# A change to a kernel

A Trainium2 kernel in Tile. Each change is traced through the code before it is run; then its result is given, and at the end why.

## The inputs

From the reference program:

~~~python
D_MODEL = 1024
BATCH = 1
SEQ = 1024
DEPTH = 1
N_META = 16
GRID_W = 64
BRANCH_W = D_MODEL // 2
D_MIX = 3 * BRANCH_W
NORM_EPS = 1e-6
NA_HD = 64
NA_HEADS = BRANCH_W // NA_HD
WIN_R = 8
WIN_C = 16
GLA_HEADS = 4
GLA_DV = BRANCH_W // GLA_HEADS
GLA_DK = GLA_DV // 2
GLA_KW = GLA_HEADS * GLA_DK
GLA_LR = 16
GLA_NORMALIZER = 16.0
GLA_CHUNK = 64
GLA_NORM_EPS = 1e-5
RW_N = 64
RW_HEADS = BRANCH_W // RW_N
RW_W_LORA = 64
RW_A_LORA = 64
RW_V_LORA = 32
RW_GN_EPS = 64e-5
CONV_W = 3
NA_COLS = 4 * BRANCH_W
GLA_COLS = 2 * GLA_KW + 2 * BRANCH_W + 2 * GLA_LR
RW_SHIFT_COLS = 3 * BRANCH_W + 2 * RW_W_LORA + 2 * RW_A_LORA
RW_COLS = RW_SHIFT_COLS + BRANCH_W
P_IN = NA_COLS + GLA_COLS + RW_COLS
kernel_name = 'hymba_na_gla_rwkv7_bidir_encoder'
_first_inputs = setup_inputs
_narrow_inputs = setup_inputs
~~~

The reference program's inputs, by name, type and shape:

~~~text
x: float32 [1, 1024, 1024]
meta: float32 [16, 1024]
norm_g: float32 [1, 1024]
w_in: float32 [1, 1024, 5920]
w_out: float32 [1, 1536, 1024]
na_rpb: float32 [1, 8, 15, 31]
gla_g_up: float32 [1, 2, 16, 256]
gla_g_b: float32 [1, 2, 256]
gla_norm_g: float32 [1, 128]
rw_conv: float32 [1, 3, 1792]
rw_w0: float32 [1, 2, 512]
rw_w_up: float32 [1, 2, 64, 512]
rw_a0: float32 [1, 2, 512]
rw_a_up: float32 [1, 2, 64, 512]
rw_k_k: float32 [1, 512]
rw_k_a: float32 [1, 512]
rw_r_k: float32 [1, 512]
rw_ln_g: float32 [1, 512]
rw_ln_b: float32 [1, 512]
rw_v0: float32 [0, 512]
rw_v_down: float32 [0, 512, 32]
rw_v_up: float32 [0, 32, 512]
final_norm_g: float32 [1024]
~~~

## The kernel

This version passes the check below. Parts that the changes do not touch are left out, as marked.

~~~python
from contextlib import ExitStack
import numpy as np
import concourse.bass as bass
from concourse import mybir
# ... lines 5 to 10 stand in the diff
T = 1024
NM = 16
L = T + NM
LP = 1088
PAD = LP - L
C = 64
NCH = LP // C
P_IN = 5920
NEG = -1.0e30
KAPPA = float(0.5 * np.exp(-0.5))
FULL = ((0, 348), (348, 694), (694, 1040))
GRID = ((16, 528), (528, 1040))
NAB = 2048
GQ, GK, GV, GG, GD = 2048, 2304, 2560, 3072, 3584
RWB = 3616
# ... lines 26 to 30 left out
for _name, _w in (
    ("norm_g", 8), ("gla_gb", 4), ("gla_ng", 1), ("conv", 42), ("w0", 8), ("a0", 8),
    ("k_k", 4), ("k_a", 4), ("r_k", 4), ("ln_g", 4), ("ln_b", 4),
):
    COLS[_name] = (_n, _n + _w)
    _n += _w
NCOLS = _n
def emit(ctx, tc, a, out, tap=lambda *x: None):
    nc = tc.nc
    V, S, G, PE = nc.vector, nc.scalar, nc.gpsimd, nc.tensor
    PS = bass.MemoryType.PSUM
    const = ctx.enter_context(tc.tile_pool(name="const", bufs=1))
    dram = ctx.enter_context(tc.tile_pool(name="dram", bufs=1, space=bass.MemoryType.DRAM))
    ident = const.tile([128, 128], F32, name="ident")
    nc.sync.dma_start(out=ident, in_=a["ident"])
    cols = const.tile([128, NCOLS], F32, name="cols")
    nc.sync.dma_start(out=cols, in_=a["cols"])
# ... lines 48 to 54 stand in the diff
    for i, v in enumerate((1e-6, 1e-5, 64e-5)):
        G.memset(small[:, i:i + 1], v)
# ... lines 57 to 62 stand in the diff
        hp = ph.enter_context(tc.tile_pool(name="hp", bufs=1))
        wp = ph.enter_context(tc.tile_pool(name="wp", bufs=2))
        pp = ph.enter_context(tc.tile_pool(name="pp", bufs=2, space=PS))
        hhi = hp.tile([128, 8, L], F32R, name="hhi")
        hlo = hp.tile([128, 8, L], F32R, name="hlo")
        with tc.tile_pool(name="xp", bufs=1) as xp:
            def rms(xt, n):
                ss = xp.tile([128, 1], F32, name="ss", bufs=4)
                junk = xp.tile([128, D], F32, name="junk", bufs=2)
                S.activation(junk[:n], xt[:n], AF.Square, accum_out=ss[:n])
                sd = xp.tile([128, 1], F32, name="sd", bufs=4)
                S.activation(sd[:n], ss[:n], AF.Sqrt, scale=1.0 / D, bias=small[:n, 0:1])
                rs = xp.tile([128, 1], F32, name="rs", bufs=4)
                V.reciprocal(rs[:n], sd[:n])
                V.tensor_scalar(out=xt[:n], in0=xt[:n], scalar1=rs[:n], scalar2=None, op0=ALU.mult)
# ... lines 78 to 80 left out
            mps = pp.tile([128, 8, 16], F32, name="mps", tag="t")
            for k in range(8):
                PE.transpose(out=mps[:, k, :], in_=mt[:, k * 128:(k + 1) * 128], identity=ident[0:16, 0:16])
            mf = xp.tile([128, 8, 16], F32, name="mf")
            g0 = COLS["norm_g"][0]
            V.tensor_tensor(out=mf, in0=mps, in1=cols[:, g0:g0 + 8, None].broadcast_to([128, 8, 16]), op=ALU.mult)
            S.copy(hhi[:, :, 0:16], mf)
            V.tensor_tensor(out=hlo[:, :, 0:16], in0=mf, in1=hhi[:, :, 0:16].bitcast(F32), op=ALU.subtract)
            for half in range(2):
                xts = []
                for t in range(4):
                    xt = xp.tile([128, D], F32, name="xt", bufs=5)
                    r0 = (half * 4 + t) * 128
# ... lines 94 to 96 left out
                c0 = 16 + half * 512
                for k in range(8):
                    ps = pp.tile([128, 512], F32, name="hps", tag="s" if k % 2 else "t")
                    for t in range(4):
                        PE.transpose(out=ps[:, t * 128:(t + 1) * 128], in_=xts[t][:, k * 128:(k + 1) * 128], identity=ident)
                    S.activation(hhi[:, k, c0:c0 + 512], ps, AF.Copy, scale=col("norm_g", k))
                    V.scalar_tensor_tensor(out=hlo[:, k, c0:c0 + 512], in0=ps, scalar=col("norm_g", k),
                                           in1=hhi[:, k, c0:c0 + 512].bitcast(F32), op0=ALU.mult, op1=ALU.subtract)
        tap("hhi", hhi.bitcast(F32))
        tap("hlo", hlo.bitcast(F32))
        w_v = a["w_in"].rearrange("(k p) c -> p k c", p=128)
        def proj(c0, chunks, evac):
# ... lines 109 to 111 left out
            G.dma_start(out=hi, in_=w_v[:, :, c0:c0 + 128])
            lo = wp.tile([128, 8, 128], F32R, name="wlo")
            G.tensor_tensor(out=lo, in0=raw, in1=hi.bitcast(F32), op=ALU.subtract)
            for (n0, n1) in chunks:
                ps = pp.tile([128, 512], F32, name="pj")
                i = 0
                for k in range(8):
                    for (w, h) in ((hi, hhi), (hi, hlo), (lo, hhi)):
                        PE.matmul(ps[:, 0:n1 - n0], lhsT=w[:, k, :], rhs=h[:, k, n0:n1], start=(i == 0), stop=(i == 23))
                        i += 1
                evac(ps[:, 0:n1 - n0], n0, n1)
        glx = ExitStack()
        gl = glx.enter_context(tc.tile_pool(name="gl", bufs=1, side="right"))
# ... lines 125 to 132 left out
        for pr in range(2):
# ... lines 134 to 155 left out
            for e in range(2):
                h = 2 * pr + e
                G.memset(K2[e][:, 0:PAD], 0.0)
                LG = gl.tile([128, LP], F32, name="LG")
                MN = gl.tile([128, LP], F32, name="MN")
                GB = gl.tile([128, LP], F32, name="GB")
# ... lines 162 to 176 left out
                E1 = LG
                E2 = MN
                S.activation(E1, GB, AF.Exp, scale=1.0 / 16.0)
                S.activation(E2, GB, AF.Exp, scale=-1.0 / 16.0)
                dec = gl.tile([128, NCH], F32, name="dec")
# ... lines 182 to 237 left out
                O = gl.tile([128, T], F32, name="O", tag="vo")
                sq = GB
# ... lines 240 to 250 left out
                    ps = pp.tile([128, 512], F32, name="nps", tag="t")
# ... lines 252 to 265 left out
        def win_evac(dst):
            def f(ps, n0, n1):
                if n0 == 0:
                    S.copy(dst[:, :, 352:368], ps[:, None, 0:16].broadcast_to([128, 4, 16]))
                lo, hi = max(n0, 16), n1
                while lo < hi:
                    t0 = lo - 16
                    r = t0 // 64
                    t1 = min(hi - 16, (r + 1) * 64)
                    base = r * 32 if r < 11 else 368 + (r - 11) * 32
                    nr = 1
                    if t0 == r * 64:
                        last = 11 if r < 11 else 16
                        nr = max(1, min((hi - 16 - t0) // 64, last - r))
                        if (hi - 16 - t0) >= 64:
                            t1 = t0 + nr * 64
                        else:
                            nr = 0
                    else:
                        nr = 0
                    src = ps[:, t0 + 16 - n0:t1 + 16 - n0]
                    for w, cs in enumerate((0, 8, 24, 32)):
                        if nr:
                            o = dst[:, w, base:base + nr * 32].rearrange("p (r c) -> p r c", c=32)
                            i = src.rearrange("p (r c) -> p r c", c=64)[:, :, cs:cs + 32]
                        else:
                            a0, a1 = max(t0 - r * 64, cs), min(t1 - r * 64, cs + 32)
                            if a0 >= a1:
                                continue
                            o = dst[:, w, base + a0 - cs:base + a1 - cs]
                            i = src[:, a0 - (t0 - r * 64):a1 - (t0 - r * 64)]
                        (S.copy if w % 2 else V.tensor_copy)(o, i)
                    lo = t1 + 16
            return f
        WCH = ((0, 400), (400, 720), (720, 1040))
        for p in range(4):
# ... lines 302 to 324 left out
            def ev_g(ps, n0, n1):
                S.activation(th[:, n0 - 16:n1 - 16], ps, AF.Tanh, scale=0.5)
                V.tensor_scalar(out=gh[:, n0 - 16:n1 - 16], in0=ps, scalar1=0.5, scalar2=None, op0=ALU.mult)
            proj(1536 + 128 * p, GRID, ev_g)
            V.scalar_tensor_tensor(out=gh, in0=th, scalar=1.0, in1=gh, op0=ALU.add, op1=ALU.mult)
# ... lines 330 to 332 left out
            for half in range(2):
                lo, n = HALF_LO[half], HALF_N[half]
                for cb in range(4):
                    kind = (0, 1, 1, 2)[cb]
                    rsl = slice(8 * half, 8 * half + 8)
                    csl = slice(16 * cb, 16 * cb + 16)
                    oq = na.tile([128, 128], F32, name="oq", bufs=2)
                    for e in range(2):
                        h = 2 * p + e
                        es = slice(64 * e, 64 * e + 64)
                        sps = pp.tile([128, 512], F32, name="sps", tag="s")
                        PE.matmul(sps[:, 0:n], lhsT=qT[es, (half * 4 + cb) * 128:(half * 4 + cb + 1) * 128], rhs=kW[es, cb, lo:lo + n], start=True, stop=True)
                        bt = na.tile([128, 400], F32, name="bt", bufs=2)
                        nc.sync.dma_start(out=bt[:, 0:n], in_=a["nab"][h, half, kind, :, 0:n])
                        sc = na.tile([128, 400], F32, name="sc", bufs=2)
                        mx = na.tile([128, 1], F32, name="mx", bufs=4)
                        V.tensor_tensor_reduce(out=sc[:, 0:n], in0=sps[:, 0:n], in1=bt[:, 0:n], scale=1.0, scalar=-3.0e38,
                                               op0=ALU.add, op1=ALU.max, accum_out=mx)
# ... lines 351 to 353 left out
                        S.activation(sc[:, 0:n], sc[:, 0:n], AF.Exp, bias=nm, accum_out=sm)
                        rc = na.tile([128, 1], F32, name="rc", bufs=4)
                        V.reciprocal(rc, sm)
                        blocks = (((0, 128, VC[:, cb, 0, es]), (128, 128, VC[:, cb, 1, es]), (256, 112, VC[0:112, cb, 2, es]))
                                  if half == 0 else
                                  ((0, 128, VC[:, cb, 1, es]), (128, 112, VC[0:112, cb, 2, es]), (240, 128, VC[:, cb, 3, es]),
                                   (368, 32, VE[:, cb, es])))
                        tps = pp.tile([128, 4, 128], F32, name="tps", tag="t")
                        pT = na.tile([128, 4, 128], F32, name="pT", bufs=2)
                        for j, (b, m, _) in enumerate(blocks):
                            PE.transpose(out=tps[0:m, j, :], in_=sc[:, b:b + m], identity=ident)
                        full = [j for j, x in enumerate(blocks) if x[1] == 128]
                        for j, (b, m, _) in enumerate(blocks):
                            (S.copy if j % 2 else V.tensor_copy)(pT[0:m, j, :], tps[0:m, j, :])
                        ops = pp.tile([128, 64], F32, name="o_ps", tag="g")
                        for j, (b, m, vv) in enumerate(blocks):
                            PE.matmul(ops, lhsT=pT[0:m, j, :], rhs=vv, start=(j == 0), stop=(j == len(blocks) - 1))
                        V.tensor_scalar(out=oq[:, es], in0=ops, scalar1=rc, scalar2=None, op0=ALU.mult)
                    fps = pp.tile([128, 128], F32, name="fps", tag="g")
                    PE.transpose(out=fps, in_=oq, identity=ident)
                    V.tensor_tensor(out=ov[:, rsl, csl], in0=fps.rearrange("p (r c) -> p r c", c=16), in1=gv[:, rsl, csl], op=ALU.mult)
            nc.sync.dma_start(out=oscr[p], in_=oT)
        glx.close()
        rw = ph.enter_context(tc.tile_pool(name="rw", bufs=2, side="right"))
        for i in (12, 13, 4, 0, 8, 5, 1, 9, 6, 2, 10, 7, 3, 11):
            Z = rw.tile([128, L + 2], F32, name="Z")
            G.memset(Z[:, 0:1], 0.0)
            G.memset(Z[:, L + 1:L + 2], 0.0)
            proj(RWB + 128 * i, FULL, lambda ps, n0, n1: S.copy(Z[:, 1 + n0:1 + n1], ps))
            zt = rw.tile([128, L], F32, name="zt")
            c = COLS["conv"][0] + 3 * i
            V.tensor_scalar(out=zt, in0=Z[:, 1:L + 1], scalar1=cols[:, c + 1:c + 2], scalar2=None, op0=ALU.mult)
            for tp, sl in ((0, slice(0, L)), (2, slice(2, L + 2))):
                V.scalar_tensor_tensor(out=zt, in0=Z[:, sl], scalar=cols[:, c + tp:c + tp + 1], in1=zt, op0=ALU.mult, op1=ALU.add)
# ... lines 388 to 464 stand in the diff
                else:
                    V.tensor_tensor_scan(out=Sd[d][:, 0:C], data0=smask[:, 0:C], data1=Sd[d][:, 0:C], initial=0.0,
                                         op0=ALU.mult, op1=ALU.add)
                    rv = Sd[d][:, C:][:, ::-1]
                    V.tensor_tensor_scan(out=rv, data0=smask[:, 0:T], data1=rv, initial=0.0, op0=ALU.mult, op1=ALU.add)
# ... lines 470 to 491 stand in the diff
                    PE.transpose(out=ps[0:w, j, :], in_=vx[:, k0:k0 + w], identity=ident)
                lo_ = 1 if n0 < 0 else 0
                up_ = min(m, NCH - 1 - n0)
# ... lines 495 to 674 stand in the diff
        pp = ph.enter_context(tc.tile_pool(name="po", bufs=4, space=PS))
        fg = ow.tile([128, D], F32, name="fg")
        nc.sync.dma_start(out=fg, in_=a["fng"].broadcast_to([128, D]))
        whi, wlo = [], []
        for i in range(12):
            raw = op.tile([128, D], F32, name="wr")
            nc.scalar.dma_start(out=raw, in_=a["w_out"][i * 128:(i + 1) * 128, :])
            hi = ow.tile([128, D], F32R, name=f"owh{i}")
            G.dma_start(out=hi, in_=a["w_out"][i * 128:(i + 1) * 128, :])
            lo = ow.tile([128, D], F32R, name=f"owl{i}")
            G.tensor_tensor(out=lo, in0=raw, in1=hi.bitcast(F32), op=ALU.subtract)
            whi.append(hi)
            wlo.append(lo)
        for t in range(8):
            oh = op.tile([128, 12, 128], F32R, name="oh")
# ... lines 690 to 693 left out
            S.copy(oh, orr)
            V.tensor_tensor(out=ol, in0=orr, in1=oh.bitcast(F32), op=ALU.subtract)
# ... lines 696 to 698 left out
            for c0 in (0, 512):
                ps = pp.tile([128, 512], F32, name="ops")
                n = 0
                for i in range(12):
                    for (l, w) in ((oh, whi[i]), (ol, whi[i]), (oh, wlo[i])):
                        PE.matmul(ps, lhsT=l[:, i, :], rhs=w[:, c0:c0 + 512], start=(n == 0), stop=(n == 35))
                        n += 1
                V.tensor_tensor(out=y[:, c0:c0 + 512], in0=ps, in1=xr[:, c0:c0 + 512], op=ALU.add)
            ss = op.tile([128, 1], F32, name="ss")
            S.activation(xr, y, AF.Square, accum_out=ss)
            sd = op.tile([128, 1], F32, name="sd")
            S.activation(sd, ss, AF.Sqrt, scale=1.0 / D, bias=small[:, 0:1])
            rs = op.tile([128, 1], F32, name="rs")
            V.reciprocal(rs, sd)
            V.scalar_tensor_tensor(out=y, in0=y, scalar=rs, in1=fg, op0=ALU.mult, op1=ALU.mult)
            nc.sync.dma_start(out=out[t * 128:(t + 1) * 128, :], in_=y)
def _columns(inputs):
    f = lambda v, n: np.asarray(v, np.float32).reshape(n, 128).T
# ... lines 717 to 731 left out
    for k in ("k_k", "k_a", "r_k", "ln_g", "ln_b"):
        put(k, f(inputs["rw_" + k][0], 4))
    return c
def _bias(rpb):
    rpb = np.asarray(rpb)
    out = np.full((8, 2, 3, 128, 400), NEG, np.float32)
    for half in range(2):
# ... lines 739 to 742 left out
        for kind, (q0, k0) in enumerate(((0, 0), (16, 8), (48, 32))):
            for qr in range(8):
                r = 8 * half + qr
                rs = min(max(r - 4, 0), 8)
                for qc in range(16):
                    c = q0 + qc
                    cs = min(max(c - 8, 0), 48)
# ... lines 750 to 754 left out
def _consts():
# ... lines 756 to 762 left out
    im = np.zeros((128, 7, 2, 64), np.float32)
    for l in range(6):
        m = 1 << l
        same = (s[:, None] // (2 * m)) == (t[None] // (2 * m))
        s1, t1 = (s[:, None] // m) % 2 == 1, (t[None] // m) % 2 == 1
# ... lines 768 to 788 left out
def build(arr, tap=None):
# ... lines 790 to 803 left out
~~~

## The check

Each version is built for the chip and then run in the instruction-level simulator with its race detector on. The run must end, and the outputs must be finite and agree with the reference within bounds. A version can fail by a data race, a semaphore race, a deadlock, NaN or inf, wrong values, a read of memory that it has not written, or a refusal by the build. The simulator fills memory that was never written with NaN and refuses most reads of bytes that still belong to an earlier tile. Tile gives a tile its slot at its first write; tiles of one tag take their slots in the order in which the code first writes them, while other ready work may be reordered; a deadlock over slots is found when the kernel is built.

## Change 1, to the kernel above

~~~diff
--- before.py
+++ after.py
@@ -5,6 +5,7 @@
 F32 = mybir.dt.float32
 F32R = mybir.dt.float32r
 F16 = mybir.dt.float16
+BF16 = mybir.dt.bfloat16
 AF = mybir.ActivationFunctionType
 ALU = mybir.AluOpType
 D = 1024
@@ -48,7 +49,7 @@
     def col(name, i=0):
         c0 = COLS[name][0] + i
         return cols[:, c0:c0 + 1]
-    smask = const.tile([128, LP], F32, name="smask")
+    smask = const.tile([128, LP], BF16, name="smask")
     G.memset(smask, 1.0)
     G.memset(smask.rearrange("p (n c) -> p n c", c=C)[:, :, 0:1], 0.0)
     small = const.tile([128, 4], F32, name="small")
@@ -57,6 +58,13 @@
     oscr = [dram.tile([128, T], F32, name=f"oscr{i}") for i in range(12)]
     zscr = [dram.tile([128, L], F32, name=f"zscr{i}") for i in range(14)]
     gscr = [dram.tile([128, T], F32, name=f"gscr{i}") for i in range(4)]
+    nscr = dram.tile([8, L], F32, name="nscr")
+    rscr = dram.tile([8, L], F32, name="rscr")
+    hones = const.tile([128, 128], F32, name="hones")
+    nc.sync.dma_start(out=hones, in_=a["hones"])
+    hsel = const.tile([128, 2], F32, name="hsel")
+    V.tensor_copy(hsel[:, 0:1], hones[:, 0:1])
+    V.tensor_copy(hsel[:, 1:2], hones[:, 127:128])
     def chunked(t):
         return t.rearrange("p (n c) -> p n c", c=C)
     with ExitStack() as ph:
@@ -388,77 +396,98 @@
             if i == 12:
                 S.activation(zt, zt, AF.Tanh)
             nc.sync.dma_start(out=zscr[i], in_=zt)
+            if 4 <= i < 8:
+                sq = rw.tile([128, L], F32, name="sq", bufs=1)
+                S.activation(sq, zt, AF.Square, scale=col("k_k", i - 4))
+                nr = rw.tile([2, L], F32, name="nr", bufs=1)
+                for (n0, n1) in FULL:
+                    ps = pp.tile([2, 512], F32, name="nps", tag="t")
+                    PE.matmul(ps[:, 0:n1 - n0], lhsT=hsel, rhs=sq[:, n0:n1], start=True, stop=True)
+                    S.copy(nr[:, n0:n1], ps[:, 0:n1 - n0])
+                nc.sync.dma_start(out=nscr[2 * (i - 4):2 * (i - 4) + 2, :], in_=nr)
         for p in range(4):
             zt = rw.tile([128, L], F32, name="zt")
             proj(RWG + 128 * p, GRID, lambda ps, n0, n1: S.copy(zt[:, n0 - 16:n1 - 16], ps))
             nc.sync.dma_start(out=gscr[p], in_=zt[:, 0:T])
     with ExitStack() as ph:
         cp = ph.enter_context(tc.tile_pool(name="cp", bufs=1))
-        pr = ph.enter_context(tc.tile_pool(name="pr", bufs=1))
-        it = ph.enter_context(tc.tile_pool(name="it", bufs=1))
+        pr = ph.enter_context(tc.tile_pool(name="pr", bufs=2))
+        it = ph.enter_context(tc.tile_pool(name="it", bufs=2))
         pp = ph.enter_context(tc.tile_pool(name="pq", bufs=1, space=PS))
+        def mps(shape, name, dt=F32):
+            return pp.tile(shape, dt, name=name, tag="m", bufs=4)
         TW = cp.tile([128, L], F32, name="TW")
         AD = cp.tile([128, L], F32, name="AD")
         nc.sync.dma_start(out=TW, in_=zscr[12])
         nc.sync.dma_start(out=AD, in_=zscr[13])
-        wup = cp.tile([128, 512], F32, name="wup")
-        aup = cp.tile([128, 512], F32, name="aup")
-        nc.sync.dma_start(out=wup, in_=a["w_up"])
-        nc.sync.dma_start(out=aup, in_=a["a_up"])
-        hones = cp.tile([128, 128], F32, name="hones")
-        nc.sync.dma_start(out=hones, in_=a["hones"])
         hmean = cp.tile([128, 128], F32, name="hmean")
         V.tensor_scalar(out=hmean, in0=hones, scalar1=1.0 / 64.0, scalar2=None, op0=ALU.mult)
+        hselT = cp.tile([2, 128], F32, name="hselT")
+        hst = mps([2, 128], "hst")
+        PE.transpose(out=hst, in_=hsel, identity=ident)
+        V.tensor_copy(hselT, hst)
         rmask = cp.tile([128, 2, 128], F32, name="rmask")
         nc.sync.dma_start(out=rmask, in_=a["rmask"])
-        imf = cp.tile([128, 7, 2, C], F32, name="imf")
+        imf = pr.tile([128, 7, 2, C], F32, name="imf", tag="t1", bufs=1)
         nc.sync.dma_start(out=imf, in_=a["imask"])
         im = cp.tile([128, 7, 2, C], F16, name="im")
         V.tensor_copy(im, imf)
-        i32 = imf[:, 6]
-        i16 = im[:, 6]
-        hid = const.tile([128, 128], F16, name="hid")
+        i16 = im[:, 6, 0, :]
+        hid = cp.tile([128, 128], F16, name="hid")
         V.tensor_copy(hid, ident)
-        hc = cp.tile([128, 40], F32, name="hc")
+        hc = cp.tile([128, 32], F32, name="hc")
         w0c, a0c, kkc, kac, rkc = (COLS[k][0] for k in ("w0", "a0", "k_k", "k_a", "r_k"))
         V.tensor_scalar(out=hc[:, 0:16], in0=cols[:, w0c:w0c + 16], scalar1=0.5, scalar2=None, op0=ALU.mult)
         V.tensor_scalar(out=hc[:, 16:20], in0=cols[:, kkc:kkc + 4], scalar1=-1.0, scalar2=None, op0=ALU.mult)
         V.tensor_scalar(out=hc[:, 20:24], in0=cols[:, kac:kac + 4], scalar1=-1.0, scalar2=None, op0=ALU.mult)
         V.tensor_scalar(out=hc[:, 24:28], in0=cols[:, kac:kac + 4], scalar1=-1.0, scalar2=1.0, op0=ALU.mult, op1=ALU.add)
         V.tensor_scalar(out=hc[:, 28:32], in0=cols[:, rkc:rkc + 4], scalar1=0.5, scalar2=None, op0=ALU.mult)
-        for p in range(4):
-            r, k = (pr.tile([128, LP], F32, name=n) for n in ("r", "k"))
-            vx = pr.tile([128, LP + C], F32, name="vx")
+        nt = cp.tile([128, 65], F32, name="nt")
+        nc.sync.dma_start(out=nt, in_=nscr.rearrange("h (q c) -> (h q) c", c=65))
+        S.activation(nt, nt, AF.Sqrt)
+        V.tensor_scalar(out=nt, in0=nt, scalar1=1e-12, scalar2=None, op0=ALU.max)
+        V.reciprocal(nt, nt)
+        nc.sync.dma_start(out=rscr.rearrange("h (q c) -> (h q) c", c=65), in_=nt)
+        SV = [cp.tile([128, NCH, 2, C], F32, name=f"SV{d}") for d in range(2)]
+        dS = [cp.tile([128, 2, C], F32, name=f"dS{d}") for d in range(2)]
+        half = (slice(0, 64), slice(64, 128))
+        def prologue(p):
+            st = {}
+            r = pr.tile([128, LP], F32, name="r")
+            k = pr.tile([128, LP], F32, name="k", bufs=1)
+            vx = pr.tile([128, LP + C], F32, name="vx", bufs=1)
             v = vx[:, C:]
             G.memset(vx[:, 0:C], 0.0)
             for t, i in ((k, 4 + p), (r, p), (v, 8 + p)):
                 G.memset(t[:, 0:PAD], 0.0)
                 nc.sync.dma_start(out=t[:, PAD:], in_=zscr[i])
+            rn = pr.tile([2, L], F32, name="rn", tag="t2", bufs=1)
+            nc.sync.dma_start(out=rn, in_=rscr[2 * p:2 * p + 2, :])
+            kn = pr.tile([128, LP], F32, name="kn")
+            G.memset(kn[:, 0:PAD], 0.0)
+            for (n0, n1) in FULL:
+                ps = mps([128, 512], "np_")
+                PE.matmul(ps[:, 0:n1 - n0], lhsT=hselT, rhs=rn[:, n0:n1], start=True, stop=True)
+                V.scalar_tensor_tensor(out=kn[:, PAD + n0:PAD + n1], in0=k[:, PAD + n0:PAD + n1], scalar=hc[:, 16 + p:17 + p],
+                                       in1=ps[:, 0:n1 - n0], op0=ALU.mult, op1=ALU.mult)
+            wup = pr.tile([128, 128], F32, name="wup", bufs=1)
+            aup = pr.tile([128, 128], F32, name="aup", bufs=1)
+            nc.sync.dma_start(out=wup, in_=a["w_up"][:, p * 128:(p + 1) * 128])
+            nc.sync.dma_start(out=aup, in_=a["a_up"][:, p * 128:(p + 1) * 128])
             Sd = [pr.tile([128, LP], F32, name=f"S{d}") for d in range(2)]
+            bb = [pr.tile([128, LP], F32, name=f"bb{d}") for d in range(2)]
             km = [pr.tile([128, LP], F32, name=f"km{d}") for d in range(2)]
-            bb = [pr.tile([128, LP], F32, name=f"bb{d}") for d in range(2)]
-            kn = pr.tile([128, LP], F32, name="kn")
-            t1 = pr.tile([128, LP], F32, name="t1")
-            S.activation(t1, k, AF.Square, scale=hc[:, 16 + p:17 + p])
-            for (n0, n1) in ((0, 512), (512, 1024), (1024, 1088)):
-                ps = pp.tile([128, 512], F32, name="np_", tag="m", bufs=4)
-                PE.matmul(ps[:, 0:n1 - n0], lhsT=hones, rhs=t1[:, n0:n1], start=True, stop=True)
-                S.activation(kn[:, n0:n1], ps[:, 0:n1 - n0], AF.Sqrt)
-            V.tensor_scalar(out=kn, in0=kn, scalar1=1e-12, scalar2=None, op0=ALU.max)
-            V.reciprocal(kn, kn)
-            V.scalar_tensor_tensor(out=kn, in0=k, scalar=hc[:, 16 + p:17 + p], in1=kn, op0=ALU.mult, op1=ALU.mult)
             for d in range(2):
-                ds_ = slice(64 * d, 64 * d + 64)
                 G.memset(bb[d][:, 0:PAD], 0.0)
+                G.memset(Sd[d][:, 0:PAD], 0.0)
+            for wt, src, dst, h0 in ((wup, TW, Sd, 0), (aup, AD, bb, 8)):
                 for (n0, n1) in FULL:
-                    ps = pp.tile([128, 512], F32, name="wl", tag="m", bufs=4)
-                    PE.matmul(ps[:, 0:n1 - n0], lhsT=wup[ds_, p * 128:p * 128 + 128], rhs=TW[ds_, n0:n1], start=True, stop=True)
-                    S.activation(Sd[d][:, PAD + n0:PAD + n1], ps[:, 0:n1 - n0], AF.Tanh, scale=0.5, bias=hc[:, 2 * p + d:2 * p + d + 1])
-                    ps = pp.tile([128, 512], F32, name="al", tag="m", bufs=4)
-                    PE.matmul(ps[:, 0:n1 - n0], lhsT=aup[ds_, p * 128:p * 128 + 128], rhs=AD[ds_, n0:n1], start=True, stop=True)
-                    S.activation(bb[d][:, PAD + n0:PAD + n1], ps[:, 0:n1 - n0], AF.Tanh, scale=0.5,
-                                 bias=hc[:, 8 + 2 * p + d:8 + 2 * p + d + 1])
-                G.memset(Sd[d][:, 0:PAD], 0.0)
+                    for d in range(2):
+                        ps = mps([128, 512], "wl")
+                        PE.matmul(ps[:, 0:n1 - n0], lhsT=wt[half[d]], rhs=src[half[d], n0:n1], start=True, stop=True)
+                        S.activation(dst[d][:, PAD + n0:PAD + n1], ps[:, 0:n1 - n0], AF.Tanh, scale=0.5,
+                                     bias=hc[:, h0 + 2 * p + d:h0 + 2 * p + d + 1])
+            for d in range(2):
                 V.tensor_scalar(out=Sd[d][:, PAD:], in0=Sd[d][:, PAD:], scalar1=1.0, scalar2=None, op0=ALU.add)
                 if d == 0:
                     V.tensor_tensor_scan(out=Sd[d], data0=smask, data1=Sd[d], initial=0.0, op0=ALU.mult, op1=ALU.add)
@@ -470,22 +499,25 @@
                 V.tensor_scalar(out=bb[d], in0=bb[d], scalar1=-0.5, scalar2=-0.5, op0=ALU.mult, op1=ALU.add)
                 V.tensor_scalar(out=km[d], in0=bb[d], scalar1=hc[:, 20 + p:21 + p], scalar2=hc[:, 24 + p:25 + p],
                                 op0=ALU.mult, op1=ALU.add)
-                V.tensor_tensor(out=km[d], in0=km[d], in1=k, op=ALU.mult)
-                V.tensor_tensor(out=bb[d], in0=bb[d], in1=kn, op=ALU.mult)
-            tap(f"S{p}", Sd[1])
-            tap(f"bb{p}", bb[0])
-            tap(f"km{p}", km[1])
+                G.tensor_tensor(out=km[d], in0=km[d], in1=k, op=ALU.mult)
+                G.tensor_tensor(out=bb[d], in0=bb[d], in1=kn, op=ALU.mult)
+            st.update(r=r, kn=kn, Sd=Sd, bb=bb, km=km)
+            st["vx"] = vx
             bon = pr.tile([128, T], F32, name="bon")
-            V.tensor_tensor(out=bon, in0=km[0][:, C:], in1=km[1][:, C:], op=ALU.add)
+            G.tensor_tensor(out=bon, in0=km[0][:, C:], in1=km[1][:, C:], op=ALU.add)
             V.scalar_tensor_tensor(out=bon, in0=r[:, C:], scalar=hc[:, 28 + p:29 + p], in1=bon, op0=ALU.mult, op1=ALU.mult)
             for c0 in (0, 512):
-                ps = pp.tile([128, 512], F32, name="bn", tag="m", bufs=4)
+                ps = mps([128, 512], "bn")
                 PE.matmul(ps, lhsT=hones, rhs=bon[:, c0:c0 + 512], start=True, stop=True)
                 V.tensor_tensor(out=bon[:, c0:c0 + 512], in0=ps, in1=v[:, C + c0:C + c0 + 512], op=ALU.mult)
-            SV = [pr.tile([128, NCH, 2, C], F32, name=f"SV{d}") for d in range(2)]
+            st["bon"] = bon
+            st["Y"] = pr.tile([128, T], F32, name="Y")
+            return st
+        def vfill(st):
+            vx = st["vx"]
             for n0 in range(-1, NCH, 4):
                 m = min(4, NCH - n0)
-                ps = pp.tile([128, 4, 128], F32, name="vt", tag="m", bufs=4)
+                ps = mps([128, 4, 128], "vt")
                 for j in range(m):
                     k0 = (n0 + j + 1) * C
                     w = min(128, LP + C - k0)
@@ -495,180 +527,196 @@
                 for d in range(2):
                     if up_ > 0:
                         S.copy(SV[d][64:128, n0 + 1:n0 + 1 + up_, 0, :], ps[64:128, 0:up_, 0:C])
-                    V.tensor_copy(SV[d][0:64, n0 + lo_:n0 + m, 1, :], ps[0:64, lo_:m, C:128])
-            dS = [pr.tile([128, 2, C], F32, name=f"dS{d}") for d in range(2)]
+                    S.copy(SV[d][0:64, n0 + lo_:n0 + m, 1, :], ps[0:64, lo_:m, C:128])
             for d in range(2):
                 G.memset(SV[d][0:64, 0, 0, :], 0.0)
                 G.memset(SV[d][64:128, 0, 1, :], 0.0)
-                G.memset(dS[d], 0.0)
-            Y = pr.tile([128, T], F32, name="Y")
-            for j in range(5):
-                ns = 1 if j == 0 else 4
-                ch = ((0, 0) if j == 0 else (4 * j - 3, 17 - 4 * j))
-                E1 = it.tile([128, 2, 4, C + 1], F32, name="E1", bufs=2)
-                E2 = it.tile([128, 2, 4, C], F32, name="E2", bufs=2)
-                BK = it.tile([128, 2, 4, 3, C], F32, name="BK", bufs=2)
-                X = it.tile([128, 2, 4, 2, 128], F32, name="X", bufs=2)
-                B = it.tile([128, 2, 4, 128], F32, name="B", bufs=2)
-                KT = it.tile([128, 2, 4, 2, C], F32, name="KT", bufs=2)
-                for d in range(2):
-                    cs = slice(ch[d], ch[d] + ns)
-                    rev = d == 1 and j > 0
-                    sv = chunked(Sd[d])[:, cs, :]
-                    G.memset(E1[:, d, 0:ns, C:C + 1] if rev else E1[:, d, 0:ns, 0:1], 1.0)
-                    inc = E1[:, d, 0:ns, 0:C] if rev else E1[:, d, 0:ns, 1:C + 1]
-                    exc = E1[:, d, 0:ns, 1:C + 1] if rev else E1[:, d, 0:ns, 0:C]
-                    S.activation(inc, sv, AF.Exp, scale=-KAPPA)
-                    S.activation(E2[:, d, 0:ns], sv, AF.Exp, scale=KAPPA)
+        def prep(st, j):
+            r, kn, Sd, bb, km = (st[n] for n in ("r", "kn", "Sd", "bb", "km"))
+            ns = 1 if j == 0 else 4
+            ch = ((0, 0) if j == 0 else (4 * j - 3, 17 - 4 * j))
+            E1 = it.tile([128, 2, 4, C + 1], F32, name="E1", bufs=1)
+            E2 = it.tile([128, 2, 4, C], F32, name="E2", bufs=1)
+            BK = it.tile([128, 2, 4, 3, C], F32, name="BK", bufs=1)
+            X = it.tile([128, 2, 4, 2, 128], F32, name="X", bufs=3)
+            B = it.tile([128, 2, 4, C], F32, name="B", bufs=3)
+            NT = it.tile([128, 2, 4, C], F32, name="NT", bufs=1)
+            KT = it.tile([128, 2, 4, 2, C], F32, name="KT", bufs=2)
+            dec = it.tile([128, 2, 4], F32, name="dec", bufs=3)
+            for d in range(2):
+                cs = slice(ch[d], ch[d] + ns)
+                rev = d == 1 and j > 0
+                sv = chunked(Sd[d])[:, cs, :]
+                G.memset(E1[:, d, 0:ns, C:C + 1] if rev else E1[:, d, 0:ns, 0:1], 1.0)
+                inc = E1[:, d, 0:ns, 0:C] if rev else E1[:, d, 0:ns, 1:C + 1]
+                exc = E1[:, d, 0:ns, 1:C + 1] if rev else E1[:, d, 0:ns, 0:C]
+                S.activation(inc, sv, AF.Exp, scale=-KAPPA)
+                S.activation(E2[:, d, 0:ns], sv, AF.Exp, scale=KAPPA)
+                G.tensor_copy(dec[:, d, 0:ns], E1[:, d, 0:ns, 0] if rev else E1[:, d, 0:ns, C])
+                for e in range(2):
+                    es = half[e]
+                    G.tensor_tensor(out=BK[es, d, 0:ns, 2 * e, :], in0=chunked(bb[d])[es, cs], in1=E2[es, d, 0:ns], op=ALU.mult)
+                G.tensor_tensor(out=BK[:, d, 0:ns, 1, :], in0=chunked(km[d])[:, cs], in1=E2[:, d, 0:ns], op=ALU.mult)
+                for e in range(2):
+                    es = half[e]
+                    V.tensor_tensor(out=X[es, d, 0:ns, e, 0:C], in0=chunked(kn)[es, cs], in1=exc[es], op=ALU.mult)
+                    V.tensor_tensor(out=X[es, d, 0:ns, e, C:128], in0=chunked(r)[es, cs], in1=inc[es], op=ALU.mult)
+                gps = [mps([128, 4, 128], f"g{e}") for e in range(2)]
+                for s in range(ns):
                     for e in range(2):
-                        es = slice(64 * e, 64 * e + 64)
-                        V.tensor_tensor(out=BK[es, d, 0:ns, 2 * e, :], in0=chunked(bb[d])[es, cs], in1=E2[es, d, 0:ns], op=ALU.mult)
-                    V.tensor_tensor(out=BK[:, d, 0:ns, 1, :], in0=chunked(km[d])[:, cs], in1=E2[:, d, 0:ns], op=ALU.mult)
+                        es = half[e]
+                        PE.matmul(gps[e][:, s, :], lhsT=BK[es, d, s, e:e + 2, :], rhs=X[es, d, s, e, :], start=True, stop=True)
+                mk = 1 if rev else 0
+                for e in range(2):
+                    bs, ks = half[e], half[1 - e]
+                    V.tensor_tensor(out=NT[bs, d, 0:ns, :], in0=gps[e][bs, 0:ns, 0:C],
+                                    in1=rmask[bs, None, mk, 0:C].broadcast_to([64, ns, C]), op=ALU.mult)
+                    V.tensor_tensor(out=B[bs, d, 0:ns, :], in0=gps[e][bs, 0:ns, C:128],
+                                    in1=rmask[bs, None, mk, C:128].broadcast_to([64, ns, C]), op=ALU.mult)
+                    V.tensor_tensor(out=X[ks, d, 0:ns, e, :], in0=gps[e][ks, 0:ns],
+                                    in1=rmask[ks, None, mk, :].broadcast_to([64, ns, 128]), op=ALU.mult)
+                tps = [mps([128, 4, C], f"t{e}") for e in range(2)]
+                for s in range(ns):
                     for e in range(2):
-                        es = slice(64 * e, 64 * e + 64)
-                        V.tensor_tensor(out=X[es, d, 0:ns, e, 0:C], in0=chunked(kn)[es, cs], in1=exc[es], op=ALU.mult)
-                        V.tensor_tensor(out=X[es, d, 0:ns, e, C:128], in0=chunked(r)[es, cs], in1=inc[es], op=ALU.mult)
-                    gps = [pp.tile([128, 4, 128], F32, name=f"g{e}", tag="m", bufs=4) for e in range(2)]
-                    for s in range(ns):
-                        for e in range(2):
-                            es = slice(64 * e, 64 * e + 64)
-                            lh = BK[es, d, s, e:e + 2, :]
-                            PE.matmul(gps[e][:, s, :], lhsT=lh, rhs=X[es, d, s, e, :], start=True, stop=True)
-                    for e in range(2):
-                        bs = slice(64 * e, 64 * e + 64)
-                        ks = slice(64 - 64 * e, 128 - 64 * e)
-                        V.tensor_tensor(out=B[bs, d, 0:ns, :], in0=gps[e][bs, 0:ns], in1=rmask[bs, None, (1 if rev else 0), :].broadcast_to([64, ns, 128]), op=ALU.mult)
-                        V.tensor_tensor(out=X[ks, d, 0:ns, e, :], in0=gps[e][ks, 0:ns], in1=rmask[ks, None, (1 if rev else 0), :].broadcast_to([64, ns, 128]), op=ALU.mult)
-                    tps = [pp.tile([128, 4, C], F32, name=f"t{e}", tag="m", bufs=4) for e in range(2)]
-                    for s in range(ns):
-                        for e in range(2):
-                            es = slice(64 * e, 64 * e + 64)
-                            lh = BK[es, d, s, e:e + 2, :]
-                            PE.transpose(out=tps[e][:, s, :], in_=lh, identity=ident[es, es])
-                    for e in range(2):
-                        S.copy(KT[:, d, 0:ns, e, :], tps[e][:, 0:ns])
-                lvl = slice(0, 1) if j == 0 else slice(0, 2)
-                def msk(l):
-                    return im[:, l, :, None, :].broadcast_to([128, 2, ns, C])
-                def msk0(l):
-                    return im[:, l, 0:1, None, :].broadcast_to([128, 2, ns, C]) if j == 0 else msk(l)
-                NT = B[:, :, 0:ns, 0:C]
-                Nh = it.tile([128, 2, 4, C], F16, name="Nh")[:, :, 0:ns]
-                Nl = it.tile([128, 2, 4, C], F16, name="Nl")[:, :, 0:ns]
-                Ni = it.tile([128, 2, 4, C], F16, name="Ni")[:, :, 0:ns]
-                V.tensor_copy(Nh, NT)
-                V.tensor_tensor(out=Nl, in0=NT, in1=Nh, op=ALU.subtract)
-                V.tensor_tensor(out=Ni, in0=Nh, in1=msk(6), op=ALU.subtract)
-                Xc = it.tile([128, 2, 4, C], F16, name="Xc", bufs=2)[:, :, 0:ns]
-                V.tensor_tensor(out=Xc, in0=Nh, in1=msk0(0), op=ALU.mult)
-                V.tensor_tensor(out=Xc, in0=Xc, in1=msk(6), op=ALU.add)
-                def mm(lh, rh, dst, start=True, stop=True):
-                    for d in range(2):
-                        for s in range(ns):
-                            for e in range(2):
-                                es = slice(64 * e, 64 * e + 64)
-                                PE.matmul(dst[es, d, s, :], lhsT=lh[es, d, s, :], rhs=rh[es, d, s, :], start=start, stop=stop)
-                xps = pp.tile([128, 2, 4, C], F16, name="xps", tag="m", bufs=4)
+                        es = half[e]
+                        PE.transpose(out=tps[e][:, s, :], in_=BK[es, d, s, e:e + 2, :], identity=ident[es, es])
+                for e in range(2):
+                    S.copy(KT[:, d, 0:ns, e, :], tps[e][:, 0:ns])
+            def msk(l):
+                return im[:, l, 0:1, None, :].broadcast_to([128, 2, ns, C]) if j == 0 else im[:, l, :, None, :].broadcast_to([128, 2, ns, C])
+            def h16(name, bufs=2):
+                return it.tile([128, 2, 4, C], F16, name=name, bufs=bufs)[:, :, 0:ns]
+            NT = NT[:, :, 0:ns]
+            Nh, Nl, Ni = h16("Nh"), h16("Nl"), h16("Ni")
+            V.tensor_copy(Nh, NT)
+            V.tensor_tensor(out=Nl, in0=NT, in1=Nh, op=ALU.subtract)
+            V.tensor_tensor(out=Ni, in0=Nh, in1=msk(6), op=ALU.subtract)
+            Xc = h16("Xc", 3)
+            V.tensor_tensor(out=Xc, in0=Nh, in1=msk(0), op=ALU.mult)
+            V.tensor_tensor(out=Xc, in0=Xc, in1=msk(6), op=ALU.add)
+            def each(f):
                 for d in range(2):
                     for s in range(ns):
                         for e in range(2):
-                            es = slice(64 * e, 64 * e + 64)
-                            PE.transpose(out=xps[es, d, s, :], in_=Xc[es, d, s, :], identity=hid[es, es])
-                Tc = it.tile([128, 2, 4, C], F16, name="Tc", bufs=2)[:, :, 0:ns]
-                S.copy(Tc, xps[:, :, 0:ns])
-                for l in range(1, 6):
-                    O = it.tile([128, 2, 4, C], F16, name="O_", bufs=2)[:, :, 0:ns]
-                    V.tensor_tensor(out=O, in0=Nh, in1=msk0(l), op=ALU.mult)
-                    fps = pp.tile([128, 2, 4, C], F32, name="fps", tag="m", bufs=4)
-                    mm(O, Tc, fps)
-                    Fc = it.tile([128, 2, 4, C], F16, name="Fc", bufs=2)[:, :, 0:ns]
-                    V.tensor_tensor(out=Fc, in0=fps[:, :, 0:ns], in1=msk(6), op=ALU.add)
-                    p1 = pp.tile([128, 2, 4, C], F32, name="p1", tag="m", bufs=4)
-                    mm(Xc, Fc, p1)
-                    p2 = pp.tile([128, 2, 4, C], F32, name="p2", tag="m", bufs=4)
-                    mm(Fc, Xc, p2)
-                    Tc = it.tile([128, 2, 4, C], F16, name="Tc", bufs=2)[:, :, 0:ns]
-                    Xc = it.tile([128, 2, 4, C], F16, name="Xc", bufs=2)[:, :, 0:ns]
-                    S.copy(Tc, p1[:, :, 0:ns])
-                    S.copy(Xc, p2[:, :, 0:ns])
-                eps = pp.tile([128, 2, 4, C], F32, name="eps", tag="m", bufs=4)
+                            f(half[e], d, s)
+            def mm(lh, rh, dst, start=True):
+                each(lambda es, d, s: PE.matmul(dst[es, d, s, :], lhsT=lh[es, d, s, :], rhs=rh[es, d, s, :], start=start, stop=True))
+            def eye(dst):
+                if j == 0:
+                    for d in range(2):
+                        PE.matmul(dst[:, d, 0, :], lhsT=hid, rhs=i16, start=(d == 0), stop=False)
+                else:
+                    PE.matmul(dst, lhsT=hid, rhs=i16[:, None, :].broadcast_to([128, 8, C]), start=True, stop=False)
+            xps = mps([128, 2, 4, C], "xps", F16)
+            each(lambda es, d, s: PE.transpose(out=xps[es, d, s, :], in_=Xc[es, d, s, :], identity=hid[es, es]))
+            Tc = h16("Tc", 3)
+            S.copy(Tc, xps[:, :, 0:ns])
+            for l in range(1, 6):
+                O = h16("O_")
+                V.tensor_tensor(out=O, in0=Nh, in1=msk(l), op=ALU.mult)
+                fps = mps([128, 2, 4, C], "fps")
+                eye(fps)
+                mm(O, Tc, fps, False)
+                Fc = h16("Fc")
+                S.copy(Fc, fps[:, :, 0:ns])
+                p1 = mps([128, 2, 4, C], "p1")
+                mm(Xc, Fc, p1)
+                p2 = mps([128, 2, 4, C], "p2")
+                mm(Fc, Xc, p2)
+                Tc, Xc = h16("Tc", 3), h16("Xc", 3)
+                S.copy(Tc, p1[:, :, 0:ns])
+                V.tensor_copy(Xc, p2[:, :, 0:ns])
+            eps = mps([128, 2, 4, C], "eps")
+            eye(eps)
+            mm(Ni, Tc, eps, False)
+            mm(Nl, Tc, eps, False)
+            Ec = h16("Fc")
+            S.copy(Ec, eps[:, :, 0:ns])
+            cps = mps([128, 2, 4, C], "cps")
+            mm(Ec, Xc, cps)
+            TT = it.tile([128, 2, 4, C], F32, name="TT", bufs=2)
+            V.tensor_tensor(out=TT[:, :, 0:ns], in0=cps[:, :, 0:ns], in1=Xc, op=ALU.add)
+            return dict(X=X, B=B, KT=KT, TT=TT, dec=dec, ch=ch, ns=ns)
+        def chain(st, im_, j):
+            X, B, KT, TT, dec_, ch, ns = (im_[n] for n in ("X", "B", "KT", "TT", "dec", "ch", "ns"))
+            Y = st["Y"]
+            for i in range(ns):
                 for d in range(2):
-                    for s in range(ns):
+                    s = ns - 1 - i if (d and j) else i
+                    n = ch[d] + s
+                    nxt = (n - 1 if j else 16) if d else n + 1
+                    sv = SV[d]
+                    dec = dec_[:, d, s:s + 1]
+                    last = j == 4 and i == 3
+                    cps = pp.tile([128, 3, C], F32, name=f"c{d}")
+                    for e in range(2):
+                        PE.matmul(cps[half[e], 0, :], lhsT=X[:, d, s, e, 0:C], rhs=sv[:, n, e, :], start=True, stop=True)
+                    if not last:
                         for e in range(2):
-                            es = slice(64 * e, 64 * e + 64)
-                            PE.matmul(eps[es, d, s, :], lhsT=Ni[es, d, s, :], rhs=Tc[es, d, s, :], start=True, stop=False)
-                            PE.matmul(eps[es, d, s, :], lhsT=Nl[es, d, s, :], rhs=Tc[es, d, s, :], start=False, stop=True)
-                Ec = it.tile([128, 2, 4, C], F16, name="Fc", bufs=2)[:, :, 0:ns]
-                V.tensor_tensor(out=Ec, in0=eps[:, :, 0:ns], in1=msk(6), op=ALU.add)
-                cps = pp.tile([128, 2, 4, C], F32, name="cps", tag="m", bufs=4)
-                mm(Ec, Xc, cps)
-                TT = it.tile([128, 2, 4, C], F32, name="TT", bufs=2)
-                V.tensor_tensor(out=TT[:, :, 0:ns], in0=cps[:, :, 0:ns], in1=Xc, op=ALU.add)
-                tap(f"TT{p}_{j}", TT[:, :, 0:ns])
-                tap(f"B{p}_{j}", B[:, :, 0:ns])
-                for i in range(ns):
-                    for d in range(2):
-                        s = ns - 1 - i if d else i
-                        n = ch[d] + s
-                        nxt = (n - 1 if j else 16) if d else n + 1
-                        sv = SV[d]
-                        rev = d == 1 and j > 0
-                        dec = E1[:, d, s, 0:1] if rev else E1[:, d, s, C:C + 1]
-                        cpz = pp.tile([128, 3, C], F32, name=f"c{d}")
-                        last = (j == 4 and i == 3)
-                        es_ = (slice(0, 64), slice(64, 128))
+                            G.tensor_scalar(out=dS[d][half[e], e, :], in0=sv[half[e], n, e, :], scalar1=dec[half[e]], scalar2=None, op0=ALU.mult)
+                    U = it.tile([128, C], F32, name=f"U{d}")
+                    V.tensor_copy(U, cps[:, 0, :])
+                    for e in range(2):
+                        PE.matmul(cps[half[e], 1, :], lhsT=TT[half[e], d, s, :], rhs=U[half[e], :], start=True, stop=True)
+                    if n:
+                        yps = pp.tile([128, C], F32, name="yps", bufs=2)
                         for e in range(2):
-                            PE.matmul(cpz[es_[e], 0, :], lhsT=X[:, d, s, e, 0:C], rhs=sv[:, n, e, :], start=True, stop=True)
-                        if not last:
-                            for e in range(2):
-                                G.tensor_scalar(out=dS[d][es_[e], e, :], in0=sv[es_[e], n, e, :], scalar1=dec[es_[e]], scalar2=None, op0=ALU.mult)
-                        U = it.tile([128, C], F32, name=f"U{d}", bufs=2)
-                        V.tensor_copy(U, cpz[:, 0, :])
+                            PE.matmul(yps[half[e]], lhsT=sv[:, n, e, :], rhs=X[:, d, s, e, C:128], start=True, stop=False)
+                    S.copy(sv[0:64, n, 0, :], cps[0:64, 1, :])
+                    V.tensor_copy(sv[64:128, n, 1, :], cps[64:128, 1, :])
+                    if not last:
                         for e in range(2):
-                            PE.matmul(cpz[es_[e], 1, :], lhsT=TT[es_[e], d, s, :], rhs=U[es_[e], :], start=True, stop=True)
-                        if n:
-                            yps = pp.tile([128, C], F32, name="yps", bufs=2)
-                            for e in range(2):
-                                PE.matmul(yps[es_[e]], lhsT=sv[:, n, e, :], rhs=X[:, d, s, e, C:128], start=True, stop=False)
-                        S.copy(sv[0:64, n, 0, :], cpz[0:64, 1, :])
-                        V.tensor_copy(sv[64:128, n, 1, :], cpz[64:128, 1, :])
-                        if n:
-                            for e in range(2):
-                                PE.matmul(yps[es_[e]], lhsT=sv[es_[e], n, e, :], rhs=B[es_[e], d, s, C:128], start=False, stop=True)
-                        if not last:
-                            for e in range(2):
-                                PE.matmul(cpz[es_[e], 2, :], lhsT=KT[:, d, s, e, :], rhs=sv[:, n, e, :], start=True, stop=True)
-                            for e in range(2):
-                                V.scalar_tensor_tensor(out=sv[es_[e], nxt, e, :], in0=cpz[es_[e], 2, :], scalar=dec[es_[e]],
-                                                       in1=dS[d][es_[e], e, :], op0=ALU.mult, op1=ALU.add)
-                        if n:
-                            yd = Y[:, (n - 1) * C:n * C]
-                            first = (n <= 8) == (d == 0)
-                            if first:
-                                S.copy(yd, yps)
-                            else:
-                                V.tensor_tensor(out=yd, in0=yps, in1=yd, op=ALU.add)
-            mu = pr.tile([128, T], F32, name="mu")
+                            PE.matmul(cps[half[e], 2, :], lhsT=KT[:, d, s, e, :], rhs=sv[:, n, e, :], start=True, stop=True)
+                        for e in range(2):
+                            V.scalar_tensor_tensor(out=sv[half[e], nxt, e, :], in0=cps[half[e], 2, :], scalar=dec[half[e]],
+                                                   in1=dS[d][half[e], e, :], op0=ALU.mult, op1=ALU.add)
+                    if n:
+                        for e in range(2):
+                            PE.matmul(yps[half[e]], lhsT=sv[half[e], n, e, :], rhs=B[half[e], d, s, :], start=False, stop=True)
+                        yd = Y[:, (n - 1) * C:n * C]
+                        if (n <= 8) == (d == 0):
+                            S.copy(yd, yps)
+                        else:
+                            V.tensor_tensor(out=yd, in0=yps, in1=yd, op=ALU.add)
+        def finish(st, p):
+            Y, bon = st["Y"], st["bon"]
+            mu = pr.tile([128, T], F32, name="mu", tag="t1", bufs=1)
+            t1 = pr.tile([128, T], F32, name="t2", tag="t2", bufs=1)
             for c0 in (0, 512):
-                ps = pp.tile([128, 512], F32, name="mn", tag="m", bufs=4)
+                ps = mps([128, 512], "mn")
                 PE.matmul(ps, lhsT=hmean, rhs=Y[:, c0:c0 + 512], start=True, stop=True)
                 V.tensor_tensor(out=Y[:, c0:c0 + 512], in0=Y[:, c0:c0 + 512], in1=ps, op=ALU.subtract)
             S.activation(mu, Y, AF.Square)
             for c0 in (0, 512):
-                ps = pp.tile([128, 512], F32, name="vr", tag="m", bufs=4)
+                ps = mps([128, 512], "vr")
                 PE.matmul(ps, lhsT=hmean, rhs=mu[:, c0:c0 + 512], start=True, stop=True)
                 S.activation(t1[:, c0:c0 + 512], ps, AF.Ln, bias=small[:, 2:3])
-            S.activation(t1[:, 0:T], t1[:, 0:T], AF.Exp, scale=-0.5)
-            V.tensor_tensor(out=Y, in0=Y, in1=t1[:, 0:T], op=ALU.mult)
+            S.activation(t1, t1, AF.Exp, scale=-0.5)
+            V.tensor_tensor(out=Y, in0=Y, in1=t1, op=ALU.mult)
             V.tensor_scalar(out=Y, in0=Y, scalar1=col("ln_g", p), scalar2=col("ln_b", p), op0=ALU.mult, op1=ALU.add)
-            V.tensor_tensor(out=Y, in0=Y, in1=bon, op=ALU.add)
-            zg = pr.tile([128, T], F32, name="zg")
-            nc.sync.dma_start(out=zg, in_=gscr[p])
-            S.activation(mu, zg, AF.Tanh, scale=0.5)
-            V.scalar_tensor_tensor(out=zg, in0=mu, scalar=1.0, in1=zg, op0=ALU.add, op1=ALU.mult)
-            V.scalar_tensor_tensor(out=Y, in0=Y, scalar=0.5, in1=zg, op0=ALU.mult, op1=ALU.mult)
+            G.tensor_tensor(out=Y, in0=Y, in1=bon, op=ALU.add)
+            nc.sync.dma_start(out=t1, in_=gscr[p])
+            S.activation(mu, t1, AF.Tanh, scale=0.5)
+            V.scalar_tensor_tensor(out=t1, in0=mu, scalar=1.0, in1=t1, op0=ALU.add, op1=ALU.mult)
+            V.scalar_tensor_tensor(out=Y, in0=Y, scalar=0.5, in1=t1, op0=ALU.mult, op1=ALU.mult)
             nc.sync.dma_start(out=oscr[8 + p], in_=Y)
-            tap(f"orw{p}", Y)
+        AHEAD = 2
+        units = [(p, j) for p in range(4) for j in range(5)]
+        sts, preps = {}, {}
+        nxt_prep = 0
+        for u, (p, j) in enumerate(units):
+            while nxt_prep < len(units) and nxt_prep <= u + AHEAD:
+                q, jj = units[nxt_prep]
+                if jj == 0:
+                    sts[q] = prologue(q)
+                preps[q, jj] = prep(sts[q], jj)
+                nxt_prep += 1
+            if j == 0:
+                vfill(sts[p])
+            with tc.high_priority():
+                chain(sts[p], preps.pop((p, j)), j)
+            if j == 4:
+                finish(sts.pop(p), p)
     with ExitStack() as ph:
         op = ph.enter_context(tc.tile_pool(name="op", bufs=2))
         ow = ph.enter_context(tc.tile_pool(name="ow", bufs=1))
~~~

### Trace

1. Hunks in order.
 - BF16 is added and `smask` becomes bf16.
 - DRAM tiles `nscr` and `rscr`, and const tiles `hones` [128,128] and `hsel` [128,2], are added.
 - In the rw loop, items 4 to 7 gain `sq`, `nr`, a PSUM tile on tag "t" and a store to `nscr`.
 - In the recurrence phase, `pr` and `it` default to bufs=2. `mps` gives tag "m" with 4 slots. `imf` shares tag "t1" with `mu`, `rn` shares "t2" with the late `t2`. `SV` and `dS` move to `cp`.
 - The body splits into `prologue`, `vfill`, `prep`, `chain` and `finish`, driven with `AHEAD = 2`. X, B and dec have 3 slots, KT and TT have 2.
 - The identity is now added by the PE through `eye`.

2. Does each new name have its bytes before use? `hsel` copies columns 0 and 127 of `hones`, after its DMA. `nr` covers 0..1040 through FULL. Each i in 4..7 stores rows 2(i-4) and the next, so all 8 rows of `nscr` are written before `nt` loads them. The view has 8·16 = 128 rows of 65, and 16·65 = 1040. `rscr` is stored whole before `rn` reads two rows. `hselT` is a [2,128] transpose of `hsel`. The pad of `kn` is memset. Nothing is missing here.

3. `dS` loses its memset. It is written as `dS[d][half[e], e, :]` and read in exactly those halves, under the same `not last`. Closed.

4. Engine legality. The new G operations (`km`, `bb`, `bon`, `BK`, `dec`, final `Y`, and the memset of the pad of `kn`) take SBUF operands only. The PSUM reads are on V or S. `xps` is an fp16 transpose output. The bf16 `smask` is an SBUF input that VectorE converts.

5. `eye`: for j>0 one matmul writes 8·64 = 512 columns with start=True, then blocks add with start=False. For j=0, d=0 clears the bank's bits over all four quadrants, and d=1 without start finds them clear and overwrites. This matches the zero-region rule in the Trainium skill's PSUM page. `mm(..., False)` then adds to the two written 64-column blocks. Closed.

6. PSUM count in the phase: m 4, c0 1, c1 1, yps 2, which is 8 banks of 8.

7. SBUF in the phase, bytes per partition, padded to 32.
 - const: ident 512, cols 91 columns → 384, smask 2176, small 32, hones 512, hsel 32 = 3648.
 - cp: TW and AD 8320, hmean 512, hselT 512, rmask 1024, im 1792, hid 256, hc 128, nt 288, SV 17408, dS 1024 = 31264.
 - pr: t1 4096, r 8704, k 4352, vx 4608, t2 4160, kn 8704, wup and aup 1024, S/bb/km 52224, bon 8192, Y 8192 = 104256.
 - it: E1 2080, E2 2048, BK 6144, X 24576, B 6144, NT 2048, KT 8192, dec 96, Nh/Nl/Ni 6144, Xc 3072, Tc 3072, O_ 2048, Fc 2048, TT 4096, U 1024 = 72832.
 - Total 212000, against about 208 KiB in the Trainium skill's SBUF page. It fits by about 800 bytes, provided `_n` starts at 0, which is in a left-out line.

8. Driver, first trip, u=0: `while ... nxt_prep <= u + AHEAD` runs for 0, 1 and 2. So prologue(0), prep(0), prep(1) and prep(2) are all emitted, then `vfill(sts[0])`, then chain(0). At u=1 prep(3) precedes chain(1). At u=3 the prologue of p=1 is emitted with unit 5. At u=5 prep(7) precedes vfill(1) and chain(5).

9. Slots for three live units. X, B and dec at bufs=3 hold units 0, 1, 2. KT at bufs=2 holds units 0 and 1. Can the third KT be first written before chain(0) has run? Its first write is `S.copy(KT[:, d, 0:ns, e, :], tps[e][:, 0:ns])` in prep(2). It needs the slot of KT(0), whose last reader is `PE.matmul(cps[half[e], 2, :], lhsT=KT[:, d, s, e, :], ...)` in chain(0). For unit 0, `last` is false, so that read exists.

10. Can chain(0) move ahead of the blocked copy? It is under `tc.high_priority()`, its own PSUM tags are c0, c1 and yps, and it needs nothing of prep(2). Ready work may be reordered, so two KT slots alone do not close a cycle. What else does chain(0) need? `rhs=sv[:, n, e, :]` at n=0 reads all 128 rows, including rows that only `vfill` writes: `S.copy(SV[d][64:128, n0+1:...], ps[...])` and `S.copy(SV[d][0:64, ..., 1, :], ...)`. So chain(0) waits on vfill(0).

11. What does vfill(0) need? `ps = mps([128, 4, 128], "vt")`, a slot of tag "m". Its first write comes in tag order after every m tile of prep(2), since prep(2) precedes it in the code.

12. The m slots in prep(2), by hand. For d=0, g0 and g1 take two slots, are evacuated to NT, B and X(2) (third X slot free), and release. t0 and t1 are transposed and wait for the KT(2) copies, so two slots stay held. For d=1, g0 and g1 take the other two and release after their masks. Then t0 and t1 take them and also wait on KT(2). All 4 slots are held. The next m tile, `xps`, cannot be first written, and `vt` stands behind xps, five rounds of fps/p1/p2, eps and cps.

13. Do prep(0) and prep(1) release anything that breaks this? Their m tiles are all evacuated to tiles whose slots are free or come free without chain(0), among them KT(0), KT(1), TT(0), TT(1). They finish and hold no m slot. KT(0) remains held by chain(0) alone.

14. The ring: KT(2) copy → release of KT(0) → chain(0) → vfill(0) → an m slot after the t tiles of prep(2) → KT(2) copy. High priority does not help, because `vfill` is outside that block and the edge is data plus tag order. Units 1 to 4 would be free of this, since their chain needs no m tile. Unit 5 repeats it with KT(7), KT(5) and vfill(1).

15. TT has 2 slots too. TT(2) would hold only `cps`, one m slot, leaving three for `vt`; that alone would not lock. Other rings: vx bufs=1 is last read by vfill(0) at u=0 and rewritten at u=3; k is read only within its prologue; "t2" passes rn(1) before finish(0). These close.

16. Weighing: values, operands, banks and space hold on the printed lines. The slot ring of step 14 does not depend on timing and is met while slots are assigned, before any run. The forecast is a deadlock over the KT and m slots, found at the build.

Verdict before the run: it deadlocks (chance of passing: 6 in 100).

### Result

The version deadlocked.

~~~text
DeadlockException: Deadlock detected!
Tile vx_9871 (needed by I-9872, InstMemset from kernel.py::460) is waiting for a slot of tag 'vx' (without tag= or offset=, a tile's tag is its name) of pool 'pr' (bufs=1); all of that tag's slots are held by vx_7263.
Tile r_12825 (needed by I-12831, InstMemset from kernel.py::462) is waiting for a slot of tag 'r' (without tag= or offset=, a tile's tag is its name) of pool 'pr' (bufs=2); all of that tag's slots are held by r_7261, r_9869.
Tile kn_12837 (needed by I-12838, InstMemset from kernel.py::467) is waiting for a slot of tag 'kn' (without tag= or offset=, a tile's tag is its name) of pool 'pr' (bufs=2); all of that tag's slots are held by kn_7273, kn_9881.
Tile bb0_12854 (needed by I-12858, InstMemset from kernel.py::481) is waiting for a slot of tag 'bb0' (without tag= or offset=, a tile's tag is its name) of pool 'pr' (bufs=2); all of that tag's slots are held by bb0_7290, bb0_9898.
Tile S0_12852 (needed by I-12859, InstMemset from kernel.py::482) is waiting for a slot of tag 'S0' (without tag= or offset=, a tile's tag is its name) of pool 'pr' (bufs=2); all of that tag's slots are held by S0_7288, S0_9896.
Tile bb1_12855 (needed by I-12860, InstMemset from kernel.py::481) is waiting for a slot of tag 'bb1' (without tag= or offset=, a tile's tag is its name) of pool 'pr' (bufs=2); all of that tag's slots are held by bb1_7291, bb1_9899.
Tile S1_12853 (needed by I-12861, InstMemset from kernel.py::482) is waiting for a slot of tag 'S1' (without tag= or offset=, a tile's tag is its name) of pool 'pr' (bufs=2); all of that tag's slots are held by S1_7289, S1_9897.
Tile wup_12848 (needed by I-12850, InstDMACopy from kernel.py::475) is waiting for a slot of tag 'wup' (without tag= or offset=, a tile's tag is its name) of pool 'pr' (bufs=1); all of that tag's slots are held by wup_9892.
[cut]
~~~

## Trying a fix

Step 14 found it. `vx_9871` waits for `vx_7263`, whose last reader is the stuck `vfill(sts[0])`; the `r`, `kn`, `bb` and `S` lines are prologues queued behind. The list is cut before KT and m. `vfill` must precede `prep(q, 2)`; a third KT slot exceeds the about 800 bytes left.

~~~diff
--- before.py
+++ after.py
@@ -710,8 +710,8 @@
                 if jj == 0:
                     sts[q] = prologue(q)
+                if jj == AHEAD:
+                    vfill(sts[q])
                 preps[q, jj] = prep(sts[q], jj)
                 nxt_prep += 1
-            if j == 0:
-                vfill(sts[p])
             with tc.high_priority():
                 chain(sts[p], preps.pop((p, j)), j)
~~~

`prep(q, 2)` is emitted at u = 5q, so `vfill` still follows the last chain of the previous p, which `SV` needs, and precedes the KT copy that waits. Its `vt` tiles queue only behind work that ends without the new chain: at u = 5, `prep(6)` waits on chain(4) alone. No bytes are added. A fault that the deadlock hid, in space or in values, remains the main risk. Chance of passing: 83 in 100.

The patched version stopped with an error in the simulator.

~~~text
RuntimeError: I-7442: start=False matmul into fps_7437 outside an open accumulation group in that PSUM bank (none started, already stopped, or the data belongs to another group): missing start=True?
~~~

### A second try, on top of the first

The deadlock is gone; the build ends, and a fault that it hid now shows. The message refuses a start=False matmul into `fps_7437`. In the first prep, j = 0, `eye` issues two matmuls for `fps`, start=True and then start=False, and `mm(O, Tc, fps, False)` adds four, each with stop=True. At one number per matmul after 7437, I-7442 is the fifth: d=1, e=0. The d=0 block on those partitions has already stopped the group. Step 5 checked the written bits but not the stops. The `eps` lines repeat the slip: `Ni` stops before `Nl` adds. A repair must give every block one start and one stop at its last addition. Opening each block with its own identity matmul follows the start/stop pairing that the `eps` code had before the change.

~~~diff
--- before.py
+++ after.py
@@ -602,10 +602,10 @@
             def mm(lh, rh, dst, start=True):
                 each(lambda es, d, s: PE.matmul(dst[es, d, s, :], lhsT=lh[es, d, s, :], rhs=rh[es, d, s, :], start=start, stop=True))
-            def eye(dst):
-                if j == 0:
-                    for d in range(2):
-                        PE.matmul(dst[:, d, 0, :], lhsT=hid, rhs=i16, start=(d == 0), stop=False)
-                else:
-                    PE.matmul(dst, lhsT=hid, rhs=i16[:, None, :].broadcast_to([128, 8, C]), start=True, stop=False)
+            def acc(dst, rh, *lhs):
+                def block(es, d, s):
+                    PE.matmul(dst[es, d, s, :], lhsT=hid[es, es], rhs=i16[es, :], start=True, stop=False)
+                    for i, lh in enumerate(lhs):
+                        PE.matmul(dst[es, d, s, :], lhsT=lh[es, d, s, :], rhs=rh[es, d, s, :], start=False, stop=(i == len(lhs) - 1))
+                each(block)
             xps = mps([128, 2, 4, C], "xps", F16)
             each(lambda es, d, s: PE.transpose(out=xps[es, d, s, :], in_=Xc[es, d, s, :], identity=hid[es, es]))
@@ -616,6 +616,5 @@
                 V.tensor_tensor(out=O, in0=Nh, in1=msk(l), op=ALU.mult)
                 fps = mps([128, 2, 4, C], "fps")
-                eye(fps)
-                mm(O, Tc, fps, False)
+                acc(fps, Tc, O)
                 Fc = h16("Fc")
                 S.copy(Fc, fps[:, :, 0:ns])
@@ -628,7 +627,5 @@
                 V.tensor_copy(Xc, p2[:, :, 0:ns])
             eps = mps([128, 2, 4, C], "eps")
-            eye(eps)
-            mm(Ni, Tc, eps, False)
-            mm(Nl, Tc, eps, False)
+            acc(eps, Tc, Ni, Nl)
             Ec = h16("Fc")
             S.copy(Ec, eps[:, :, 0:ns])
~~~

Each 64 by 64 block now starts with the identity and stops at its last product before the next block on its partitions starts, so no addition meets a stopped group. A later start clears bits, not data, and finished blocks are not added to again. There are up to 16 identity matmuls per tile instead of one; no tile or byte is added. Values and races not yet reached in the run remain the risk. Chance of passing: 85 in 100.

The patched version passed the check.

The run confirms that moving `vfill` breaks the ring and that the regrouped additions satisfy the check; it was not made on a chip. The move of `vfill` cures the deadlock. The regrouping only satisfies the check's rule on stops, and gives up the single wide identity matmul for j > 0. "`vfill` must precede" is too strong: a third KT slot, with space freed, would break the ring too. "Waits on chain(4) alone" leaves out chain(3), which holds the X, B and dec slots that `prep(6)` takes; both end without chain(5). "Every block" needs no start or stop of its own: by the message's rule the wide identity matmul could stay, if only the last addition on each half of the partitions stopped the group. "Instead of one" was two at j = 0.

## Why change 1 failed

The rule that decides the deadlock is in the check's text: a tile gets its slot at its first write, and tiles of one tag are first written in code order. Before the change the "vt" tiles of a pair came ahead of all its prep work, and each chain was emitted before the next unit's prep, so two KT slots sufficed.

The second rule is the simulator's: here, as its message puts it, a start=False matmul has to meet a group that is still open in that PSUM bank. Before the change each `eps` block paired one start with one stop. The Trainium skill's PSUM page says that the flag for the last matmul has no observable effect on hardware, so this second objection is the checker's alone.

On a chip. The build stops while the instructions are being ordered, so no program exists and nothing reaches a chip.

The trace in hindsight. The forecast was right, and by the right cause. Steps 9 to 14 decided it: the KT slot, the dependence of chain 0 on `vfill`, and the four m slots. The counts of steps 6 and 7 hold: 8 PSUM banks, and 212000 bytes, under about 208 KiB. Step 7 rested on a left-out line for the start of `_n`; the passing run had no complaint about space.

Step 5 was closed too early. It followed the written bits, which settle what a chip adds, but not the `stop=True` on each block, and step 16 carried its verdict along. The first try's run met that slip as soon as the deadlock was gone. The patched version passed, so the values and races of the change hold under the check with those two places mended.

To carry over. When a software pipeline runs prep stages ahead of a chain, count the live units of every tag against its `bufs`. Then check whether the blocked prep keeps a tile that the oldest chain needs from its first write, by holding every slot of that tile's tag or by an earlier tile of the tag that cannot be written yet. For a PSUM group, follow the stops as well as the starts: here the simulator refused an addition on partitions of the bank where the group had already stopped.
